# Hybrid transformer layer: mLSTM and attention branches, gated convolutional feed-forward

A Trainium2 kernel in Tile, and a series of changes to it. Each change is traced through the code, then its result is given.

The kernel streams weight chunks of [128, 2048] F32 in the order of `chunk_order`, loading most of them five steps ahead into a `raw` slot and splitting them two steps ahead into an F32R high part `wh` and a remainder `wl`. Every large product is three matmuls into PSUM: high by high, high by low and low by high. Steps `qm` to `gb` build the mLSTM and attention branches per group, `wa`, `wb` and `wo` merge them into the first layer norm, and the interleaved `up` and `dn` steps form the gated feed-forward block and the second norm. Most steps' PSUM results are evacuated in the next step by `elem_work`, which places weight splits at the `None` entries of the work list and runs any that remain after it. Pools are opened and closed along the step loop to reuse SBUF, and the framework derives all semaphores and slot releases from the accesses to tiles.

## The inputs

The reference program's inputs, by name, type and shape:

~~~text
x: float32 [1, 256, 1024]
w_in: float32 [1, 1024, 9224]
b_in: float32 [1, 9224]
conv_qk: float32 [1, 4, 2048]
mlstm_norm: float32 [1, 1024]
rel_bias: float32 [32, 8]
w_branch_a: float32 [1, 1024, 1024]
w_branch_b: float32 [1, 1024, 1024]
w_out: float32 [1, 1024, 1024]
ln1_g: float32 [1, 1024]
ln1_b: float32 [1, 1024]
w_up: float32 [1, 1024, 5632]
conv_ffn: float32 [1, 3, 5632]
w_down: float32 [1, 2816, 1024]
ln2_g: float32 [1, 1024]
ln2_b: float32 [1, 1024]
~~~

## The kernel

This version passes the check below. Parts that the changes do not touch are left out, as marked.

~~~python
import math
from contextlib import ExitStack
import numpy as np
import concourse.bass as bass
import concourse.tile as tile
from concourse import mybir
from concourse._compat import with_exitstack
F32 = mybir.dt.float32
F32R = mybir.dt.float32r
BF16 = mybir.dt.bfloat16
AF = mybir.ActivationFunctionType
ALU = mybir.AluOpType
PSUM = bass.MemoryType.PSUM
DRAM = bass.MemoryType.DRAM
P = 128
S = 256
D = 1024
KT = D // P
NG = 4
D_FF = 2816
NF = D_FF // P
NB = 32
REL_MAX = 128
ALPHA = 2.0 ** 0.25
EPS = 1e-5
ATT_SCALE = 128.0 ** -0.5
NEG = -1.0e30
LTOE = 384
WCOLS = KT * 264 + 64
V_BQM, V_BKM, V_BQB, V_BKB, V_BVB, V_BGA, V_BGB = 0, 8, 16, 24, 32, 40, 48
V_CQK, V_NORM, V_LN1G, V_LN1B, V_CFF = 56, 120, 128, 136, 144
NV = V_CFF + 3 * 2 * NF
O_QM, O_KM, O_VM, O_O, O_I, O_F = 0, 1024, 2048, 3072, 4096, 4100
O_QB, O_KB, O_VB, O_GA, O_GB = 4104, 5128, 6152, 7176, 8200
def chunk_order():
    order = [("o", c) for c in range(4)]
    for g in range(NG):
        order += [("qm", g), ("qb", g), ("km", g), ("kb", g), ("vm", g), ("vb", g), ("ga", g), ("gb", g)]
    for c in range(4):
        order += [("wa", c), ("wb", c)]
    order += [("wo", c) for c in range(4)]
    order += [("up", i) for i in range(4)]
    for d in range(8):
        order += [("dn", d), ("up", 2 * d + 4), ("up", 2 * d + 5)]
    order += [("up", 20), ("up", 21), ("dn", 8), ("dn", 9), ("dn", 10)]
    assert sum(k == "up" for k, _ in order) == NF and sum(k == "dn" for k, _ in order) == NF // 2
    return order
def shift(kind, i):
    if kind in ("vm", "vb", "o"):
        return 48
    if kind in ("wa", "wb"):
        return 56
    if kind == "dn":
        return 40
    return 0 if kind == "wo" else 16
class Kernel:
    def __init__(self, ctx, tc, wst, wif, xt, x, vec, rows, bif, rel, ident, onehot, out):
        self.ctx, self.tc, self.nc = ctx, tc, tc.nc
        self.wst, self.wif_d, self.xt_d, self.x_d, self.vec_d = wst, wif, xt, x, vec
        self.rows_d, self.bif_d, self.rel_d = rows, bif, rel
        self.ident_d, self.onehot_d, self.out = ident, onehot, out
        self.order = chunk_order()
        self.raw, self.w, self.extra = {}, {}, {}
        self.evac, self.side_pe, self.side_elem, self.mixed = {}, {}, {}, {}
    def load(self, s):
        if s >= len(self.order):
            return
        t = self.stream.tile([P, 2048], F32, tag="raw", name=f"raw{s}", bufs=3)
        self.nc.sync.dma_start(t, self.wst[s])
        self.raw[s] = t
    def split_into(self, wh, wl, raw):
        self.nc.scalar.copy(wh, raw)
        self.nc.vector.tensor_sub(wl, raw, wh.bitcast(F32))
    def split(self, s):
        for f in self.split_parts(s):
            f()
    def split_parts(self, s):
        if s >= len(self.order) or s in self.w:
            return []
        raw = self.raw.pop(s)
        if s in self.extra:
            wh, wl = self.extra.pop(s)
            a = 8
        else:
            wh = self.stream.tile([P, WCOLS], F32R, tag="wh", name=f"wh{s}", bufs=3)
            wl = self.stream.tile([P, WCOLS], F32R, tag="wl", name=f"wl{s}", bufs=3)
            a = shift(*self.order[s])
        e, z, n, _ = odd(*self.order[s])
        wh, wl = (t[:, a - e:a + 2048 + z] for t in (wh, wl))
        edges = sorted({0, 256 if e else 0, 1024, 2048 - n, 2048})
        cuts = [(*(t[:, self.col(s, b):self.col(s, b) + d - b] for t in (wh, wl)), raw[:, b:d])
                for b, d in zip(edges, edges[1:])]
        self.w[s] = (wh, wl)
        return [lambda c=c: self.split_into(*c) for c in cuts]
    def col(self, s, c):
        e, z, n, _ = odd(*self.order[s])
        return c + (e if c >= 256 else 0) + (z if c >= 2048 - n else 0)
    def mm3(self, ps, ah, al, bh, bl, start, stop, first=None):
        mm = self.nc.tensor.matmul
        mm(ps, ah if first is None else first, bh, start=start, stop=False)
        mm(ps, ah, bl, start=False, stop=False)
        mm(ps, al, bh, start=False, stop=stop)
    def mm_feat(self, s, ps, xh, xl, mid=None):
        wh, wl = self.w.pop(s)
        _, _, n, first = odd(*self.order[s])
        ks = list(range(KT))
        for i, j in enumerate((1, 0) if first and n == P else (0, 1)):
            if i and mid:
                mid()
            js = ks[-1:] + ks[:-1] if first and 256 - n <= j * P else ks
            for k in js:
                a = self.col(s, k * 256 + j * P)
                self.mm3(ps[:, j, :], wh[:, a:a + P], wl[:, a:a + P], xh[:, k, :], xl[:, k, :], k == js[0],
                         k == js[-1])
    def mm_tok(self, s, ps, xh, xl, toks=(0, 1), kouter=False, ks=range(KT), first=None):
        todo = [(k, t) for k in ks for t in toks] if kouter else [(k, t) for t in toks for k in ks]
        for k, t in todo:
            c = slice(t * P, (t + 1) * P)
            a = self.col(s, k * 256)
            wh, wl = (w[:, a:a + 256] for w in self.w[s])
            self.mm3(ps[t], xh[:, k, c], xl[:, k, c], wh, wl, k == 0, k == KT - 1,
                     first if (k, t) == todo[0] else None)
    def ps_main(self, name):
        return self.psum.tile([P, 2, 256], F32, tag="mm", name=name, bufs=3)
    def ps_side(self, shape, name):
        return self.psum.tile(shape, F32, tag="sd", name=name, bufs=5)
    def run(self):
        tc, nc, ctx = self.tc, self.nc, self.ctx
        const = ctx.enter_context(tc.tile_pool(name="const", bufs=1))
        self.stream = ctx.enter_context(tc.tile_pool(name="stream", bufs=3))
        self.psum = ctx.enter_context(tc.tile_pool(name="psum", bufs=1, space=PSUM))
        dram = ctx.enter_context(tc.tile_pool(name="dram", bufs=1, space=DRAM))
        self.const = const
        ctx.enter_context(tc.manual_schedule())
        y_cm = tc.tile_pool(name="y", bufs=1, side="right")
        yp = y_cm.__enter__()
        mix_cm = tc.tile_pool(name="mix", bufs=1)
        mp = mix_cm.__enter__()
        self.yp, self.mp = yp, mp
        pre_cm = tc.tile_pool(name="pre", bufs=1)
        self.xp = xp = pre_cm.__enter__()
        warm = xp.tile([P, 512], BF16, name="warm")
        nc.vector.memset(warm, 0.0)
        wps = self.ps_side([P, 512], "warm_ps")
        for i in range(8):
            nc.tensor.matmul(wps, warm[:, :P], warm, start=True, stop=True)
        xraw = xp.tile([P, KT, S], F32, tag="xraw", name="xraw")
        xth = mp.tile([P, KT, S], F32R, name="xth")
        xtl = mp.tile([P, KT, S], F32R, name="xtl")
        self.xth, self.xtl = xth, xtl
        bo = xp.tile([P, D], F32, name="bo")
        self.bvm = mp.tile([P, D], F32, name="bvm")
        bif = xp.tile([P, 8], F32, name="bif")
        ident = const.tile([P, P], F32, name="ident")
        vec = const.tile([P, NV], F32, name="vec")
        rel = xp.tile([NB, 8], F32, name="rel")
        onehot = xp.tile([NB, LTOE], F32, name="onehot")
        self.wif = xp.tile([P, KT, 8], F32, name="wif")
        self.xfirst = mp.tile([P, P + 16], F32R, name="xfirst")[:, 16:]
        sga = yp.tile([P, KT, S], F32, name="sga")
        self.sg = {"ga": sga, "gb": yp.tile([P, KT, S], F32, name="sgb")}
        self.yah = yp.tile([P, KT, S], F32R, name="yah")
        self.yal = yp.tile([P, KT, S], F32R, name="yal")
        self.ybh = yp.tile([P, KT, S], F32R, name="ybh")
        self.ybl = yp.tile([P, KT, S], F32R, name="ybl")
        self.sigo = sigo = mp.tile([P, 2, D], F32, name="sigo")
        self.ident, self.vec = ident, vec
        raw = [self.stream.tile([P, 2048], F32, tag="raw", name=f"raw{s}", bufs=3) for s in range(2)]
        raw += [self.sg["gb"].rearrange("p k s -> p (k s)"), sigo.rearrange("p k s -> p (k s)")]
        whl = [tuple(self.stream.tile([P, WCOLS], F32R, tag=n, name=f"{n}{s}", bufs=3) for n in ("wh", "wl"))
               for s in (0, 2, 3)]
        whl.insert(1, tuple(t.rearrange("p k s -> p (k s)") for t in (self.yah, self.yal)))
        whl[2], whl[3] = (tuple(t[:, 48:48 + KT * 264] for t in whl[s]) for s in (2, 3))
        brow = sga[0:1, :, :].rearrange("p k s -> p (k s)")
        dma = nc.sync.dma_start
        cut = [(k // 4, slice(k % 4 * 512, k % 4 * 512 + 512)) for k in range(KT)]
        pieces = {0: 1, 1: 1, 2: 1, 3: 1, 4: 2, 6: 2}
        for k, (s, c) in enumerate(cut):
            dma(xraw[:, k], self.xt_d[:, k])
            for t in (2, 3, s) if k < 2 else (2, s, 3):
                if t == s:
                    dma(raw[s][:, c], self.wst[s, :, c])
                elif k in pieces:
                    d = slice(k * 256, (k + pieces[k]) * 256)
                    dma(raw[t][:, d], self.wst[t, :, d])
                if t == 3 and k == 0:
                    dma(self.wif, self.wif_d)
            if k == 3:
                dma(brow.rearrange("p (a d) -> p a d", a=2), self.rows_d[0:2, :].unsqueeze(0))
                dma(bif, self.bif_d.to_broadcast([P, 8]))
        nc.gpsimd.partition_broadcast(bo, brow[:, 0:D])
        nc.gpsimd.partition_broadcast(self.bvm, brow[:, D:2 * D])
        for t, d in ((rel, self.rel_d), (onehot, self.onehot_d), (ident, self.ident_d), (vec, self.vec_d)):
            nc.gpsimd.dma_start(t, d)
        v3 = [t.rearrange("p (k f) -> p k f", k=KT) for t in whl[3]]
        for k, (s, c) in enumerate(cut):
            self.split_into(xth[:, k], xtl[:, k], xraw[:, k])
            if k == 0:
                nc.gpsimd.tensor_copy(self.xfirst, xth[:, 0, 0:P])
            n = pieces.get(k, 0)
            d = slice(k * 256, (k + n) * 256)
            if n:
                self.split_into(whl[2][0][:, d], whl[2][1][:, d], raw[2][:, d])
            if k >= 2:
                self.split_into(whl[s][0][:, c], whl[s][1][:, c], raw[s][:, c])
            if k == 0:
                self.split_into(v3[0][:, :, 256:264], v3[1][:, :, 256:264], self.wif)
            if n:
                self.split_into(*(t[:, k:k + n, 0:256] for t in v3),
                                raw[3][:, d].rearrange("p (k f) -> p k f", k=n))
            if k < 2:
                self.split_into(whl[s][0][:, c], whl[s][1][:, c], raw[s][:, c])
        rh, rl = (xp.tile([NB, 8], F32R, name=f"rel{n}") for n in "hl")
        oneh = self.ybl.rearrange("p k s -> p (k s)")[0:NB, 0:LTOE]
        self.split_into(rh, rl, rel)
        nc.scalar.copy(oneh, onehot)
        self.step_o(whl, bo)
        for s in range(4, 9):
            if s == 7:
                self.split(4)
            self.load(s)
        g = nc.gpsimd
        self.hl = {n: (mp.tile([P, 2, S], F32R, name=n + "h"), mp.tile([P, 2, S], F32R, name=n + "l"))
                   for n in ("qm", "km", "kb")}
        self.qb = [mp.tile([P, 2, P], d, name=f"qb{n}") for n, d in (("h", F32R), ("l", F32R), ("f", F32))]
        self.kbf = mp.tile([P, 2, P], F32, name="kbf")
        self.vb = [mp.tile([P, S], d, name=f"vb{n}") for n, d in (("h", F32R), ("l", F32R), ("f", F32))]
        self.vmh = mp.tile([P, 2, 258], F32R, name="vmh")
        self.vml = mp.tile([P, 2, 258], F32R, name="vml")
        g.memset(self.vmh[:, :, 256:258].bitcast(F32), 1.0)
        g.memset(self.vml[:, :, 256:258].bitcast(F32), 0.0)
        self.cbuf = mp.tile([P, 2, S + 3], F32, name="cbuf")
        g.memset(self.cbuf[:, :, 0:3], 0.0)
        self.nM = mp.tile([P, S], F32, name="nM")
        self.nMb = mp.tile([P, S], F32, name="nMb")
        self.toe = mp.tile([P, 2, S], F32, name="toe")
        self.cv = {n: mp.tile([P, 2, S], F32, name="cv" + n) for n in ("qm", "km")}
        self.ones4 = xp.tile([4, 2 * S], F32, name="ones4")
        g.memset(self.ones4[:, 0:S], 1.0)
        g.memset(self.ones4[:, S:2 * S], 0.0)
        self.mhalf = const.tile([P, 2], F32, name="mhalf")
        g.memset(self.mhalf, -0.5)
        N = len(self.order)
        self.start_g = {}
        for s, (kind, i) in enumerate(self.order):
            if kind == "qm":
                self.start_g[i] = s
        self.pst = {}
# ... lines 249 to 252 left out
        self.bands = [dram.tile([2, P * LTOE], F32, name=f"band{i}") for i in range(NG)]
        self.table = dram.tile([8, LTOE], F32, name="table")
        self.mrows = dram.tile([4, S], F32, name="mrows")
        att_cm = tc.tile_pool(name="att", bufs=1)
        post_cm = tc.tile_pool(name="post", bufs=1)
        mg_cm = tc.tile_pool(name="merged", bufs=1)
        ffn_cm = tc.tile_pool(name="ffn", bufs=1)
        ahead_cm = tc.tile_pool(name="ahead", bufs=1, side="right")
        first = {k: self.order.index((k, 0)) for k in ("wa", "wo", "up")}
        for f in self.side_pe.pop(3) + [self.gate_sums] + self.o_sums:
            f()
        self.split(5)
        for s, (kind, i) in list(enumerate(self.order))[4:]:
            if s == 10:
                pre_cm.__exit__(None, None, None)
                self.open_att(att_cm.__enter__())
            if s == first["wa"]:
                self.elem_work(s)
                att_cm.__exit__(None, None, None)
                mix_cm.__exit__(None, None, None)
                self.open_post(post_cm.__enter__())
                mg = mg_cm.__enter__()
                self.mgh = mg.tile([P, KT, S], F32R, name="mgh")
                self.mgl = mg.tile([P, KT, S], F32R, name="mgl")
            if s == first["wo"]:
                self.elem_work(s)
                y_cm.__exit__(None, None, None)
                zp = ahead_cm.__enter__()
                for j in range(2):
                    self.extra[first["up"] + j] = tuple(
                        zp.tile([P, 2112], F32R, name=f"ahead{n}{j}") for n in "hl")
            if s == first["up"]:
                self.elem_work(s)
                mg_cm.__exit__(None, None, None)
                self.fp = ffn_cm.__enter__()
                self.fp.tile([P, 24], F32, name="gap")
            late = s == first["up"]
            self.elem_work(s, [] if late else self.split_parts(s + 2))
            self.load(s + 5)
            if s in (first["wo"], first["wo"] + 1):
                self.split(s + 4)
            getattr(self, "step_" + kind)(s, i)
            for f in self.side_pe.pop(s, []):
                f()
            if late:
                self.split(s + 2)
        self.finish()
        ahead_cm.__exit__(None, None, None)
        ffn_cm.__exit__(None, None, None)
        post_cm.__exit__(None, None, None)
    def elem_work(self, s, split=()):
        work = self.evac.pop(s - 1, [])
        work = (list(work) if isinstance(work, (list, tuple)) else [work]) + self.side_elem.pop(s, [])
        work = self.mixed.pop(s, lambda w: w)(work)
        split = list(split)
        for f in work:
            if f is not None:
                f()
            elif split:
                split.pop(0)()
        for f in split:
            f()
    def open_att(self, ap):
        self.ap = ap
        self.pt = [(ap.tile([P, 2, P], F32R, name=f"pth{i}"), ap.tile([P, 2, P], F32R, name=f"ptl{i}"),
                    ap.tile([P, P], F32, name=f"ptf{i}")) for i in range(2)]
    def copy_band(self, g):
        self.nc.gpsimd.dma_start(self.bands[g].rearrange("h (p c) -> h p c", p=P),
                                 self.table[2 * g:2 * g + 2, :].unsqueeze(1).to_broadcast([2, P, LTOE]))
    def load_band(self, g):
        src = self.bands[g][:, 127:127 + P * (LTOE - 1)].rearrange("h (p c) -> p h c", c=LTOE - 1)
        self.nc.gpsimd.dma_start(self.toe, src[:, :, 0:S])
    def step_o(self, whl, bo):
        nc = self.nc
        mm = nc.tensor.matmul
        banks = [[self.ps_side([P, 512], f"ps_o0{t}") for t in "ab"]]
        banks += [[t.rearrange("p a b -> p (a b)")[:, 0:n] for t in (self.ps_main(f"ps_o{c}a"),
# ... lines 330 to 332 left out
        def rows(k):
            a, b = (t[:, k % 4 * 512:k % 4 * 512 + 512] for t in whl[k // 4])
            for i, n in ((1, 256), (2, 264), (0, 0)) if k < 2 else ((1, 256), (0, 0), (2, 264)):
                yield (banks[i], *((t[:, k * n:k * n + n] for t in whl[i + 1]) if i else (a, b)))
        for k in range(KT):
            def go(ps, x, w, start, stop):
                for t in range(2):
                    mm(ps[t], x[:, k, t * P:(t + 1) * P], w, start=start and k == 0, stop=stop and k == KT - 1)
            for ps, wh, wl in rows(k):
                go(ps, self.xth, wh, True, False)
                go(ps, self.xtl, wh, False, False)
                go(ps, self.xth, wl, False, True)
        cols = [slice(0, 512), slice(512, 768), slice(768, D)]
        def add(i, t):
            c = cols[i]
            nc.vector.tensor_add(self.sigo[:, t, c], banks[i][t][:, 0:c.stop - c.start], bo[:, c])
        def sig(i):
            so = self.sigo[:, :, cols[i]]
            nc.scalar.activation(so, so, AF.Sigmoid)
        self.o_sums = [lambda i=i, t=t: add(i, t) for i in (2, 1) for t in range(2)]
        self.evac[3] = [lambda t=t: add(0, t) for t in range(2)] + [None, None]
        self.side_elem.setdefault(5, []).extend([lambda i=i: sig(i) for i in range(3)])
    def step_conv(self, s, n, g):
        nc = self.nc
        ps = self.ps_main(f"ps_{n}{g}")
        self.mm_feat(s, ps, self.xth, self.xtl)
        vb = (V_BQM if n == "qm" else V_BKM) + 2 * g
        ct = (0 if n == "qm" else 8) + 2 * g
        buf, cv = self.cbuf, self.cv[n]
        vec = self.vec
        def tap(t, j):
            c = V_CQK + t * 16 + ct + j
            return vec[:, c:c + 1]
        def taps():
            for j in range(2):
# ... lines 368 to 370 left out
            for t in (2, 1, 0):
                for j in range(2):
                    nc.vector.scalar_tensor_tensor(cv[:, j, :], buf[:, j, t:t + S], tap(t, j), cv[:, j, :],
                                                   op0=ALU.mult, op1=ALU.add)
        def act():
            for m in ("qm", "km"):
                nc.scalar.activation(self.cv[m], self.cv[m], AF.Silu)
            for m in ("qm", "km"):
                self.split_into(*self.hl[m], self.cv[m])
        self.evac[s] = [taps, None, None, act] if n == "km" else [taps]
    def step_qm(self, s, g, *a):
        self.step_conv(s, "qm", g)
    def step_km(self, s, g, *a):
        self.step_conv(s, "km", g)
    def step_qb(self, s, g, *a):
        ps = self.ps_main(f"ps_qb{g}")
        self.mm_feat(s, ps, self.xth, self.xtl)
        h, l, f = self.qb
        self.evac[s] = lambda: self.split_heads(ps, V_BQB + 2 * g, slice(P, S), h, l, f)
    def step_kb(self, s, g, *a):
        ps = self.ps_main(f"ps_kb{g}")
        self.mm_feat(s, ps, self.xth, self.xtl)
        h, l = self.hl["kb"]
        self.evac[s] = lambda: self.split_heads(ps, V_BKB + 2 * g, slice(0, S), h, l, self.kbf)
# ... lines 395 to 404 left out
    def step_vm(self, s, g, *a):
# ... lines 406 to 408 left out
        tmp = self.mp.tile([P, 2, 256], F32, tag="vtmp", name=f"vtmp{g}")
        def add():
            row = self.bvm[:, g * 256:(g + 1) * 256].unsqueeze(1).to_broadcast([P, 2, 256])
            nc.vector.tensor_add(tmp, ps, row)
        def cut():
            self.split_into(self.vmh[:, :, 0:256], self.vml[:, :, 0:256], tmp)
        self.evac[s] = [add, cut]
    def step_vb(self, s, g, *a):
        nc = self.nc
        ps = self.ps_main(f"ps_vb{g}")
        self.mm_tok(s, [ps[:, 0, :], ps[:, 1, :]], self.xth, self.xtl)
        h, l, f = self.vb
        def evac():
            self.split_into(h, l, ps[:, 0, :])
            nc.scalar.copy(f, ps[:, 1, :])
        self.evac[s] = evac
# ... lines 425 to 428 left out
        def evac():
            for j in range(2):
                b = self.vec[:, voff + 2 * g + j:voff + 2 * g + j + 1]
                nc.scalar.activation(self.sg[n][:, 2 * g + j, :], ps[:, j, :], AF.Identity, bias=b)
        self.evac[s] = evac
    def step_ga(self, s, g, *a):
        self.step_gate(s, "ga", g, V_BGA)
    def step_gb(self, s, g, *a):
        self.step_gate(s, "gb", g, V_BGB)
    def rel_bias_expand(self, rel, onehot):
        nc = self.nc
        st = {}
        def pe():
            ps = self.ps_side([8, LTOE], "ps_rel")
            for i, r in enumerate(rel):
                nc.tensor.matmul(ps, r, onehot, start=i == 0, stop=i == 1)
            st["ps"] = ps
        def elem():
            ev = self.xp.tile([8, LTOE], F32, name="ev")
            nc.vector.tensor_scalar(ev, st["ps"], 1.0 / ATT_SCALE, None, op0=ALU.mult)
            nc.vector.memset(ev[:, 256:LTOE], NEG)
            nc.gpsimd.dma_start(self.table, ev)
            self.copy_band(0)
            self.load_band(0)
        self.side_pe.setdefault(3, []).append(pe)
        self.side_elem.setdefault(4, []).append(elem)
    def gates_schedule(self, bif):
# ... lines 456 to 458 left out
        def e0():
            gt = mp.tile([P, 2, 8], F32, name="gt")
            for t in range(2):
                v.tensor_add(gt[:, t, :], self.psg[t][:, 256:264], bif)
            st["gt"] = gt
        def p0():
            ps = self.ps_side([4, 2, S], "ps_gt")
            for w in range(2):
                for t in range(2):
                    nc.tensor.transpose(ps[:, w, t * P:(t + 1) * P], st["gt"][:, t, 4 * w:4 * w + 4], self.ident)
            st["ps"] = ps
        def e1():
            ps = st["ps"]
            big = mp.tile([P, KT, S], F32, tag="xraw", name="gates")
# ... lines 473 to 478 left out
        def e1b():
            fs, t1, F, G, M, nFM, nM = st["g"]
            one = self.ones4[:, 0:S]
            v.scalar_tensor_tensor(fs, fs, 0.0, t1, op0=ALU.min, op1=ALU.subtract)
            v.tensor_tensor_scan(F, one, fs, 0.0, op0=ALU.mult, op1=ALU.add)
        def e1c():
            fs, t1, F, G, M, nFM, nM = st["g"]
            v.tensor_sub(G, st["ps"][:, 0, :], F)
            v.tensor_tensor_scan(M, self.ones4[:, S:2 * S], G, 0.0, op0=ALU.max, op1=ALU.max)
        def e1d():
            fs, t1, F, G, M, nFM, nM = st["g"]
            v.tensor_scalar(self.nM[0:4, :], M, -1.0, None, op0=ALU.mult)
            v.scalar_tensor_tensor(nFM, F, -1.0, M, op0=ALU.mult, op1=ALU.subtract)
            st.update(G=G, nFM=nFM)
            nc.sync.dma_start(self.mrows, self.nM[0:4, :])
        def p1():
            ps = self.ps_side([P, 2, 2, 4], "ps_gc")
            for w, n in enumerate(("G", "nFM")):
                for t in range(2):
                    nc.tensor.transpose(ps[:, w, t, :], st[n][:, t * P:(t + 1) * P], self.ident[0:4, 0:4])
            st["gc"] = ps
        def e2():
            self.gcol = self.const.tile([P, 2, 4], F32, name="gcol")
            self.floor = self.const.tile([P, 2, 4], F32, name="floor")
            nc.scalar.copy(self.gcol, st["gc"][:, 0])
            self.floor_exp = lambda: nc.scalar.activation(self.floor, st["gc"][:, 1], AF.Exp)
# ... lines 505 to 511 left out
    def group_schedule(self, g):
# ... lines 513 to 516 left out
        def row_m():
            nc.sync.dma_start(self.nMb, self.mrows[g:g + 1, :].to_broadcast([P, S]))
# ... lines 519 to 528 left out
        def el_w():
            if g == 0:
                self.gate_cols()
            wt = self.ap.tile([P, 3, P], F32, tag="wt", name=f"wt{g}")
# ... lines 533 to 538 left out
        def el_s():
# ... lines 540 to 543 left out
            sph = self.ap.tile([P, 3, P], F32R, tag="sph", name=f"sph{g}")
            spl = self.ap.tile([P, 3, P], F32R, tag="spl", name=f"spl{g}")
# ... lines 546 to 548 left out
        def el_s2():
            sph, spl = st["sp"]
            v.tensor_sub(spl, st["spf"], sph.bitcast(F32))
# ... lines 552 to 560 left out
        def el_n1():
            mv = self.ap.tile([P, 2, 2], F32, tag="mv", name=f"mv{g}")
            den = self.ap.tile([P, 2], F32, tag="den", name=f"den{g}")
            scl = self.ap.tile([P, 2], F32, tag="scl", name=f"scl{g}")
            yt = self.ap.tile([P, 2, S], F32, tag="yt", name=f"yt{g}")
            bs = self.ap.tile([P, 2, 6], F32, tag="bs", name=f"bs{g}")
            n = st["n"]
            T = range(2)
# ... lines 569 to 591 left out
        def el_n2():
            yt, scl = st["yt"], st["scl"]
            v.tensor_mul(scl, scl, st["den"])
            for t in range(2):
                a.activation(yt[:, t, :], yt[:, t, :], AF.Copy, scale=scl[:, t:t + 1])
        def pe_y():
            psy = self.ps_side([P, 2, S], f"psy{g}")
            for j in range(2):
                for t in range(2):
                    nc.tensor.transpose(psy[:, j, t * P:(t + 1) * P], st["yt"][:, t, j * P:(j + 1) * P], self.ident)
            st["psy"] = psy
        def el_y():
            for j in range(2):
                c = 2 * g + j
                gain = self.vec[:, V_NORM + c:V_NORM + c + 1]
                a.activation(self.yah[:, c, :], st["psy"][:, j, :], AF.Copy, scale=gain)
                v.scalar_tensor_tensor(self.yal[:, c, :], st["psy"][:, j, :], gain, self.yah[:, c, :].bitcast(F32),
                                       op0=ALU.mult, op1=ALU.subtract)
        def pe_l(i):
            qh, ql, qf = self.qb
            kh, kl = self.hl["kb"]
            ps = self.ps_side([P, 2, S], f"psl{g}_{i}")
            self.mm3(ps[:, 1, :], qh[:, i, :], ql[:, i, :], kh[:, i, :], kl[:, i, :], True, True)
            nc.tensor.matmul(ps[:, 0, 0:P], qf[:, i, :], self.kbf[:, i, :], start=True, stop=True)
            st["l", i] = ps
        def el_l(i):
            h = 2 * g + i
            ps = st["l", i]
            lg = self.ap.tile([P, 3, P], F32, tag="lg", name=f"lg{h}", bufs=2)
            mx = self.ap.tile([P, 2], F32, tag="mx", name=f"mx{h}", bufs=2)
            sm = self.ap.tile([P, 2], F32, tag="sm", name=f"sm{h}", bufs=2)
# ... lines 623 to 630 left out
        def el_e(i):
            seg, mx, sm = st["m", i]
            for t, (o, p, tb) in enumerate(seg):
                a.activation(o, o, AF.Exp, bias=mx[:, t:t + 1], accum_out=sm[:, t:t + 1])
        def el_l2(i):
            seg, mx, sm = st["m", i]
            v.reciprocal(sm, sm)
            for t, (o, p, tb) in enumerate(seg):
                v.tensor_scalar(o, o, sm[:, t:t + 1], None, op0=ALU.mult)
        def pe_t(i):
            ps = self.ps_side([P, 3, P], f"pst{g}_{i}")
            for k in range(3):
                nc.tensor.transpose(ps[:, k, :], st["p", i][:, k, :], self.ident)
            st["t", i] = ps
        def el_t(i):
            th, tl, tf = self.pt[i]
            ps = st["t", i]
            self.split_into(th, tl, ps[:, 0:2, :])
            a.copy(tf, ps[:, 2, :])
# ... lines 650 to 661 left out
        def el_o():
            ps = st["o"]
            for i in range(2):
                h = 2 * g + i
                bias = self.vec[:, V_BVB + h:V_BVB + h + 1]
                a.activation(self.ybh[:, h, :], ps[:, i, :], AF.Identity, bias=bias)
                v.scalar_tensor_tensor(self.ybl[:, h, :], ps[:, i, :], bias, self.ybh[:, h, :].bitcast(F32),
                                       op0=ALU.add, op1=ALU.subtract)
        def at(where, k, f):
            where.setdefault(b + k, []).append(f)
# ... lines 672 to 697 left out
    def open_post(self, pp):
        nc = self.nc
        self.pp = pp
        self.xtok = pp.tile([P, 2, D], F32, name="xtok")
        nc.gpsimd.dma_start(self.xtok, self.x_d.rearrange("(t p) d -> p t d", p=P))
        self.load_ln_rows(0)
        self.x1 = pp.tile([P, 2, D], F32, name="x1")
        self.x1h = pp.tile([P, KT, S], F32R, name="x1h")
        self.x1l = pp.tile([P, KT, S], F32R, name="x1l")
    def load_ln_rows(self, i):
        self.lnrow = []
        for j in range(2):
            t = self.pp.tile([P, D], F32, tag=f"lnrow{j}", name=f"lnrow{i}{j}")
            self.nc.gpsimd.dma_start(t, self.rows_d[2 + 2 * i + j:3 + 2 * i + j, :].to_broadcast([P, D]))
            self.lnrow.append(t)
# ... lines 713 to 716 left out
        def evac():
            ga = self.sg["ga"][:, 2 * c:2 * c + 2, :]
            nc.scalar.activation(ga, ga, AF.Sigmoid)
            nc.vector.tensor_mul(ga, ps, ga)
# ... lines 721 to 735 left out
    def step_wo(self, s, c, *a):
# ... lines 737 to 744 left out
        w0 = s - c
        def mm(t, cc, ks=range(KT)):
            self.mm_tok(w0 + cc, [self.dst[0][cc], self.dst[1][cc]], self.mgh, self.mgl, toks=(t,), ks=ks)
        def pre(t, cols, bank):
            self.ln_part(self.st[t], self.xtok[:, t, :], self.acc[t][bank], cols)
# ... lines 750 to 756 left out
            def evac():
                pre(0, (512, 1024), 1)
                self.ln_scale(self.st[0])
                self.x1_tok(0)
# ... lines 761 to 776 left out
            def evac():
                pre(1, (768, 1024), 2)
                self.ln_scale(self.st[1])
                self.x1_tok(1)
            self.evac[s] = evac
    def ln_tiles(self, name):
        pp = self.pp
        return {"r": pp.tile([P, D], F32, tag="lnr", name="r" + name, bufs=2),
                "bs": pp.tile([P, 3, 6], F32, tag="lnbs", name="bs" + name, bufs=2),
                "mv": pp.tile([P, 2], F32, tag="lnmv", name="mv" + name, bufs=2),
                "rs": pp.tile([P, 1], F32, tag="lnrs", name="rs" + name, bufs=2), "n": 0}
    def ln_part(self, st, res, acc, cols):
        v = self.nc.vector
        c = slice(*cols)
        v.scalar_tensor_tensor(st["r"][:, c], res[:, c], ALPHA, acc, op0=ALU.mult, op1=ALU.add)
        v.bn_stats(st["bs"][:, st["n"], :], st["r"][:, c])
        st["n"] += 1
    def ln_scale(self, st):
        nc, v = self.nc, self.nc.vector
        v.bn_aggr(st["mv"], st["bs"][:, 0:st["n"], :].rearrange("p a b -> p (a b)"))
        v.tensor_scalar(st["rs"], st["mv"][:, 1:2], EPS, None, op0=ALU.add)
        nc.gpsimd.tensor_tensor(st["rs"], st["rs"], self.mhalf[:, 0:1], op=ALU.pow)
    def ln_apply(self, out, st, cols):
        self.ln_center(st, cols)
        self.ln_gain(out, st, cols)
    def ln_center(self, st, cols):
        v = self.nc.vector
        for c in cols:
            v.scalar_tensor_tensor(st["r"][:, c], st["r"][:, c], st["mv"][:, 0:1], self.lnrow[0][:, c],
                                   op0=ALU.subtract, op1=ALU.mult)
    def ln_gain(self, out, st, cols):
        v = self.nc.vector
        for c in cols:
            v.scalar_tensor_tensor(out[:, c], st["r"][:, c], st["rs"], self.lnrow[1][:, c],
                                   op0=ALU.mult, op1=ALU.add)
    def x1_tok(self, t):
        for h in range(2):
            self.ln_apply(self.x1[:, t, :], self.st[t], [slice(h * 512 + q * 256, h * 512 + q * 256 + 256)
                                                         for q in range(2)])
    def x1_transpose(self, t, h):
        ps = self.ps_main(f"ps_t{t}{h}").rearrange("p a b -> p (a b)")
        for k in range(4):
            kk = 4 * h + k
            self.nc.tensor.transpose(ps[:, k * P:(k + 1) * P], self.x1[:, t, kk * P:(kk + 1) * P], self.ident)
        self.pst[t, h] = ps
    def x1_split(self, t, h):
        k = slice(4 * h, 4 * h + 4)
        tk = slice(t * P, (t + 1) * P)
        self.split_into(self.x1h[:, k, tk], self.x1l[:, k, tk],
                        self.pst.pop((t, h)).rearrange("p (a b) -> p a b", a=4))
    def step_up(self, s, i, *a):
# ... lines 828 to 830 left out
        if i < 2:
            for k in range(KT):
                if i == 0 and k == KT - 1:
                    self.x1_transpose(1, 0)
                for j in range(2):
                    self.mm_tok(s - i + j, [self.pt_up[j][:, t, :] for t in range(2)], self.x1h, self.x1l,
                                toks=(i,), ks=(k,))
            if i == 0:
                def trans():
                    self.x1_transpose(1, 1)
                    for h in range(2):
                        self.x1_split(1, h)
                self.side_pe.setdefault(s, []).append(trans)
                return
            del self.w[s - 1], self.w[s]
            tu = self.fp.tile([P, 2, 2, S], F32, name="tu")
            def copy():
                for j in range(2):
                    self.nc.scalar.copy(tu[:, j], self.pt_up[j])
            def back():
                for j in range(2):
                    ps = self.ps_side([P, 2, S], f"ps_upT{j}")
                    for f in range(2):
                        for t in range(2):
                            self.nc.tensor.transpose(ps[:, f, t * P:(t + 1) * P], tu[:, j, t, f * P:(f + 1) * P],
                                                     self.ident)
                    self.pt_up[j] = ps
            self.evac[s] = copy
            self.back = back
            self.up_parts = [self.up_evac(j, lambda j=j: self.pt_up[j]) for j in range(2)]
            return
        ps = self.ps_main(f"ps_up{i}")
        self.mm_feat(s, ps, self.x1h, self.x1l, self.back if i == 2 else None)
        conv, gate = self.up_evac(i, lambda: ps)
        parts = [conv, None, None, gate]
        if i == 2:
            (a0, b0), (a1, b1) = self.up_parts
            parts = [a0, a1, conv, b0, None, None, b1, gate]
        self.evac[s] = parts
    def up_evac(self, i, get_ps):
        v, act, pp = self.nc.vector, self.nc.scalar, self.fp
        st = {}
        def tap(t, j):
            c = V_CFF + t * 2 * NF + j * NF + i
            return self.vec[:, c:c + 1]
        def conv():
            ps = get_ps()
            cu = st["cu"] = pp.tile([P, 2, S], F32, tag="cu", name=f"cu{i}", bufs=3)
            for j in range(2):
                act.activation(cu[:, j, :], ps[:, j, :], AF.Copy, scale=tap(2, j))
            for t in (1, 0):
                o = 2 - t
                for j in range(2):
                    v.scalar_tensor_tensor(cu[:, j, o:], ps[:, j, :S - o], tap(t, j), cu[:, j, o:],
                                           op0=ALU.mult, op1=ALU.add)
        def gate():
            cu = st["cu"]
            hh = pp.tile([P, S], F32R, tag="hh", name=f"hh{i}", bufs=6)
            hl = pp.tile([P, S], F32R, tag="hlo", name=f"hl{i}", bufs=6)
            act.activation(cu[:, 0, :], cu[:, 0, :], AF.Silu)
            v.tensor_mul(cu[:, 0, :], cu[:, 0, :], cu[:, 1, :])
            self.split_into(hh, hl, cu[:, 0, :])
            self.hid[i] = (hh, hl)
            if i == 5:
                self.load_ln_rows(1)
        return [conv, gate]
    def step_dn(self, s, d, *a):
        if d == 0:
# ... lines 899 to 902 left out
            self.quarter = self.ps_side([P, 256], "ffn12")
        def mm(dd, kk, t, ps, cols, fresh=0):
            w = [x.rearrange("p (k f) -> p k f", k=2)[:, kk, slice(*cols)] for x in self.w[s - d + dd]]
            k = 2 * dd + kk
            hh, hl = (x[:, t * P:(t + 1) * P] for x in self.hid[k])
            self.mm3(ps, hh, hl, w[0], w[1], k == fresh, k == NF - 1)
        def part(t, q):
            ps, cols = self.acc[t][q]
            self.ln_part(self.st[t], self.x1[:, t, :], ps, cols)
        d0 = NF // 2 - 3
        if d < d0:
            for kk in range(2):
                for t in range(2):
                    for ps, cols in self.acc[t]:
                        mm(d, kk, t, ps, cols)
            self.w.pop(s)
            return
        ks = [(d0 + i, kk) for i in range(3) for kk in range(2)]
        (p0, c0), (p1, c1) = self.acc[1]
        if d == d0:
            for k in ks:
                for q in self.acc[0]:
                    mm(*k, 0, *q)
            self.evac[s] = [lambda: part(0, 0), lambda: part(0, 1), lambda: self.ln_scale(self.st[0]),
                            lambda: self.ln2_out(0)]
        else:
            if d == d0 + 1:
                for k in ks:
                    mm(*k, 1, p0, c0)
                self.evac[s] = [lambda: part(1, 0)]
            else:
                for k in ks:
                    mm(*k, 1, p1[:, 0:256], (512, 768))
                for k in ks:
                    mm(*k, 1, self.quarter, (768, D), 2 * d0)
    def ln2_out(self, t):
        nc, st = self.nc, self.st[t]
        r, mv, rs = st["r"], st["mv"], st["rs"]
        def store(a, b):
            nc.sync.dma_start(self.out[0, t * P:(t + 1) * P, a:b], r[:, a:b])
        if t == 0:
            for h in range(2):
                self.ln_apply(r, st, [slice(h * 512 + q, h * 512 + q + 256) for q in (0, 256)])
                store(h * 512, h * 512 + 512)
            return
        self.ln_center(st, [slice(0, 256), slice(256, 512), slice(512, D)])
        for c in (slice(0, 384), slice(384, 768), slice(768, D)):
            self.ln_gain(r, st, [c])
            store(c.start, c.stop)
    def finish(self):
        ps = self.acc[1][1][0]
        st, x = self.st[1], self.x1[:, 1, :]
        self.ln_part(st, x, ps[:, 0:256], (512, 768))
        c = slice(768, D)
        v = self.nc.vector
        v.scalar_tensor_tensor(st["r"][:, c], x[:, c], ALPHA, ps[:, 256:512], op0=ALU.mult, op1=ALU.add)
        v.tensor_add(st["r"][:, c], st["r"][:, c], self.quarter)
        v.bn_stats(st["bs"][:, st["n"], :], st["r"][:, c])
        st["n"] += 1
        self.ln_scale(self.st[1])
        self.ln2_out(1)
@with_exitstack
def tile_hybrid_layer(ctx, tc, *args):
    Kernel(ctx, tc, *args).run()
def odd(kind, i):
    if kind == "kb":
        return 0, 8, 128, False
    if kind == "ga" and i < NG - 1:
        return 0, 8, 128, True
    if (kind, i) == ("up", 2):
        return 0, 8, 256, True
    if (kind, i) in (("vb", 3), ("up", 0), ("up", 1)):
        return 8, 0, 0, False
    return 0, 0, 0, False
_INS = ["wst", "wif", "xt", "x", "vec", "rows", "bif", "rel", "ident", "onehot"]
def _buckets(n):
    half = NB // 2
    nf = np.maximum(n, half).astype(np.float32)
    large = half + (np.log(nf / np.float32(half)) / math.log(REL_MAX / half) * (NB - half)).astype(np.int32)
    return np.where(n < half, n, np.minimum(large, NB - 1))
def _layout(w_in, b_in, conv_qk, mlstm_norm, rel_bias, w_branch_a, w_branch_b, w_out, ln1_g, ln1_b, w_up, conv_ffn,
            w_down, ln2_g, ln2_b, x):
    def cols(w, off, n=256):
        return w[:, off:off + n].reshape(KT, P, n).transpose(1, 0, 2).reshape(P, KT * n)
# ... lines 987 to 1002 left out
    def col(a):
        return a.reshape(-1, P).T
# ... lines 1005 to 1022 left out
def kernel(**inputs):
# ... lines 1024 to 1030 left out
    for name in _INS:
        a = np.ascontiguousarray(lay[name])
        arrays[f"in_{name}_dram"] = a
        args.append(nc.dram_tensor(f"in_{name}_dram", a.shape, mybir.dt.from_np(a.dtype), kind="ExternalInput").ap())
    args.append(nc.dram_tensor("out_0_dram", (1, S, D), F32, kind="ExternalOutput").ap())
# ... lines 1036 to 1040 left out
~~~

## The check

Each version is built for the chip and then run in the instruction-level simulator with its race detector on. The run must end, and the outputs must be finite and agree with the reference within bounds. A version can fail by a data race (a PSUM bank conflict among them), a semaphore race, a deadlock, NaN or inf, wrong values, a read of memory that it has not written, or a refusal by the build. The simulator fills memory that was never written with NaN and refuses most reads of bytes that still belong to an earlier tile. Tile gives a tile its slot at its first write; tiles of one tag take their slots in the order in which the code first writes them, while other ready work may be reordered; a deadlock over slots is found when the kernel is built.

## Change 1, to the kernel above

~~~diff
--- before.py
+++ after.py
@@ -65,9 +65,18 @@
     def load(self, s):
         if s >= len(self.order):
             return
-        t = self.stream.tile([P, 2048], F32, tag="raw", name=f"raw{s}", bufs=3)
+        if self.by_dma(s):
+            t = self.rawx[self.order[s][1] % 3][:, 16:2064]
+        else:
+            t = self.stream.tile([P, 2048], F32, tag="raw", name=f"raw{s}", bufs=3)
         self.nc.sync.dma_start(t, self.wst[s])
         self.raw[s] = t
+    def by_dma(self, s):
+        kind, i = self.order[s]
+        return kind == "up" and i >= 6
+    def split_in_place(self, nh, raw):
+        self.nc.scalar.activation(nh, raw, AF.Copy, scale=-1.0)
+        self.nc.gpsimd.dma_start(raw, nh.bitcast(F32), accum_op=ALU.add)
     def split_into(self, wh, wl, raw):
         self.nc.scalar.copy(wh, raw)
         self.nc.vector.tensor_sub(wl, raw, wh.bitcast(F32))
@@ -87,7 +96,7 @@
             a = shift(*self.order[s])
         e, z, n, _ = odd(*self.order[s])
         wh, wl = (t[:, a - e:a + 2048 + z] for t in (wh, wl))
-        edges = sorted({0, 256 if e else 0, 1024, 2048 - n, 2048})
+        edges = sorted({0, 256 if e else 0, 2048 if self.order[s][0] == "up" and self.order[s][1] >= 6 else 1024, 2048 - n, 2048})
         cuts = [(*(t[:, self.col(s, b):self.col(s, b) + d - b] for t in (wh, wl)), raw[:, b:d])
                 for b, d in zip(edges, edges[1:])]
         self.w[s] = (wh, wl)
@@ -100,7 +109,7 @@
         mm(ps, ah if first is None else first, bh, start=start, stop=False)
         mm(ps, ah, bl, start=False, stop=False)
         mm(ps, al, bh, start=False, stop=stop)
-    def mm_feat(self, s, ps, xh, xl, mid=None):
+    def mm_feat(self, s, ps, xh, xl, mid=None, neg=None):
         wh, wl = self.w.pop(s)
         _, _, n, first = odd(*self.order[s])
         ks = list(range(KT))
@@ -110,8 +119,14 @@
             js = ks[-1:] + ks[:-1] if first and 256 - n <= j * P else ks
             for k in js:
                 a = self.col(s, k * 256 + j * P)
-                self.mm3(ps[:, j, :], wh[:, a:a + P], wl[:, a:a + P], xh[:, k, :], xl[:, k, :], k == js[0],
-                         k == js[-1])
+                ah, al, bh, bl = wh[:, a:a + P], wl[:, a:a + P], xh[:, k, :], xl[:, k, :]
+                if neg is None:
+                    self.mm3(ps[:, j, :], ah, al, bh, bl, k == js[0], k == js[-1])
+                else:
+                    mm = self.nc.tensor.matmul
+                    mm(ps[:, j, :], ah, bh, start=k == js[0], stop=False)
+                    mm(ps[:, j, :], al, neg[:, k, :], start=False, stop=False)
+                    mm(ps[:, j, :], ah, bl, start=False, stop=k == js[-1])
     def mm_tok(self, s, ps, xh, xl, toks=(0, 1), kouter=False, ks=range(KT), first=None):
         todo = [(k, t) for k in ks for t in toks] if kouter else [(k, t) for t in toks for k in ks]
         for k, t in todo:
@@ -258,6 +273,7 @@
         mg_cm = tc.tile_pool(name="merged", bufs=1)
         ffn_cm = tc.tile_pool(name="ffn", bufs=1)
         ahead_cm = tc.tile_pool(name="ahead", bufs=1, side="right")
+        late_cm = tc.tile_pool(name="late", bufs=1, side="right")
         first = {k: self.order.index((k, 0)) for k in ("wa", "wo", "up")}
         for f in self.side_pe.pop(3) + [self.gate_sums] + self.o_sums:
             f()
@@ -286,6 +302,13 @@
                 mg_cm.__exit__(None, None, None)
                 self.fp = ffn_cm.__enter__()
                 self.fp.tile([P, 24], F32, name="gap")
+            if s == first["up"] + 2:
+                ahead_cm.__exit__(None, None, None)
+                self.lp = late_cm.__enter__()
+                self.lp.tile([P, 16], F32, name="gap2")
+                self.x1n = self.lp.tile([P, KT, S], F32R, name="x1n")
+                self.rawx = [self.lp.tile([P, 2112], F32, name=f"rawx{i}") for i in range(3)]
+                self.lp.tile([P, 48], F32, name="gap3")
             late = s == first["up"]
             self.elem_work(s, [] if late else self.split_parts(s + 2))
             self.load(s + 5)
@@ -297,7 +320,7 @@
             if late:
                 self.split(s + 2)
         self.finish()
-        ahead_cm.__exit__(None, None, None)
+        late_cm.__exit__(None, None, None)
         ffn_cm.__exit__(None, None, None)
         post_cm.__exit__(None, None, None)
     def elem_work(self, s, split=()):
@@ -860,9 +883,11 @@
             self.up_parts = [self.up_evac(j, lambda j=j: self.pt_up[j]) for j in range(2)]
             return
         ps = self.ps_main(f"ps_up{i}")
-        self.mm_feat(s, ps, self.x1h, self.x1l, self.back if i == 2 else None)
+        self.mm_feat(s, ps, self.x1h, self.x1l, self.back if i == 2 else None, self.x1n if self.by_dma(s) else None)
         conv, gate = self.up_evac(i, lambda: ps)
         parts = [conv, None, None, gate]
+        if i == 4:
+            parts += [lambda: self.nc.scalar.activation(self.x1n, self.x1h.bitcast(F32), AF.Copy, scale=-1.0)]
         if i == 2:
             (a0, b0), (a1, b1) = self.up_parts
             parts = [a0, a1, conv, b0, None, None, b1, gate]
@@ -887,8 +912,12 @@
             cu = st["cu"]
             hh = pp.tile([P, S], F32R, tag="hh", name=f"hh{i}", bufs=6)
             hl = pp.tile([P, S], F32R, tag="hlo", name=f"hl{i}", bufs=6)
-            act.activation(cu[:, 0, :], cu[:, 0, :], AF.Silu)
-            v.tensor_mul(cu[:, 0, :], cu[:, 0, :], cu[:, 1, :])
+            neg = -1.0 if i >= 6 else 1.0
+            act.activation(cu[:, 0, :], cu[:, 0, :], AF.Silu, scale=neg)
+            if i >= 6:
+                v.scalar_tensor_tensor(cu[:, 0, :], cu[:, 0, :], neg, cu[:, 1, :], op0=ALU.mult, op1=ALU.mult)
+            else:
+                v.tensor_mul(cu[:, 0, :], cu[:, 0, :], cu[:, 1, :])
             self.split_into(hh, hl, cu[:, 0, :])
             self.hid[i] = (hh, hl)
             if i == 5:
~~~

The change loads later `up` chunks into new `rawx` tiles of a `late` pool, adds `x1n`, `by_dma` and `split_in_place`, and alters `mm_feat` and `gate` for `i >= 6`. Two things are to be checked: whether the signs of `wh` and `wl` from `split_parts` match those `mm_feat` and `gate` assume, and whether `rawx` and `x1n` occupy released space and are written before each read.

`split_parts` still ends in `split_into`, so for `i >= 6` `wh` is a copy of `raw` and `wl` is `raw - wh`; `split_in_place` is called nowhere. `mm_feat` adds `ah` by `bh`, `al` by `neg` and `ah` by `bl`, with `neg` holding `-x1h`. The two `ah` terms stay positive, and only the small `wl` term changes sign. `conv` is linear in `ps`, so `cu` holds +a and +b. `gate` then forms Silu(-a) · (-1) · b = a·σ(-a)·b in place of a·σ(a)·b; at a = 2 the factor is 0.24 for 1.76. The turned `wl` term is a second fault, but of the size of a rounding remainder. The gate's fault is as large as the value and decides.

The `late` tiles take 64 + 8192 + 3·8448 + 192 = 33792 bytes per partition, exactly the four `ahead` tiles, which the first two `up` steps read last. `x1n` is written in the step after `up` 4, and each `rawx` load precedes its split. Memory holds; 16 of the 22 hidden chunks are wrong, and every output sums over them.

Verdict: it gives wrong values.

Result: the version gave wrong values.

~~~text
output 0 (1, 256, 1024): relative error 8.005e-01 (under 2e-2 is asked for); farthest at (0, 70, 567): 5.426111698150635 for -23.655149459838867
~~~

## Change 2, to the kernel above

This one passes the check and is taken as given; some later changes start from it.

~~~diff
--- before.py
+++ after.py
@@ -139,11 +139,10 @@
         self.yp, self.mp = yp, mp
         pre_cm = tc.tile_pool(name="pre", bufs=1)
         self.xp = xp = pre_cm.__enter__()
-        warm = xp.tile([P, 512], BF16, name="warm")
-        nc.vector.memset(warm, 0.0)
         wps = self.ps_side([P, 512], "warm_ps")
+        one = nc.const_aps.tensor(1.0, [P, 512], BF16)
         for i in range(8):
-            nc.tensor.matmul(wps, warm[:, :P], warm, start=True, stop=True)
+            nc.tensor.matmul(wps, one[:, :P], one, start=True, stop=True)
         xraw = xp.tile([P, KT, S], F32, tag="xraw", name="xraw")
         xth = mp.tile([P, KT, S], F32R, name="xth")
         xtl = mp.tile([P, KT, S], F32R, name="xtl")
~~~

## Change 3, to the kernel above

This one passes the check and is taken as given; a later change starts from it.

~~~diff
--- before.py
+++ after.py
@@ -71,6 +71,10 @@
     def split_into(self, wh, wl, raw):
         self.nc.scalar.copy(wh, raw)
         self.nc.vector.tensor_sub(wl, raw, wh.bitcast(F32))
+    def split_by_dma(self, wh, wl, raw):
+        self.nc.scalar.copy(wh, raw)
+        self.nc.scalar.activation(wl, raw, AF.Copy, scale=-1.0)
+        self.nc.gpsimd.dma_start(wl, raw, accum_op=ALU.add)
     def split(self, s):
         for f in self.split_parts(s):
             f()
~~~

## Change 4, on top of change 3

~~~diff
--- before.py
+++ after.py
@@ -95,7 +95,9 @@
         cuts = [(*(t[:, self.col(s, b):self.col(s, b) + d - b] for t in (wh, wl)), raw[:, b:d])
                 for b, d in zip(edges, edges[1:])]
         self.w[s] = (wh, wl)
-        return [lambda c=c: self.split_into(*c) for c in cuts]
+        kind, i = self.order[s]
+        how = self.split_by_dma if kind == "up" and i >= 6 else self.split_into
+        return [lambda c=c: how(*c) for c in cuts]
     def col(self, s, c):
         e, z, n, _ = odd(*self.order[s])
         return c + (e if c >= 256 else 0) + (z if c >= 2048 - n else 0)
~~~

The change makes `split_parts` use `split_by_dma` rather than `split_into` for `up` chunks with `i >= 6`. Two things are to be checked: whether `dma_start(wl, raw, accum_op=ALU.add)` is accepted with an F32 source and an F32R destination and leaves `raw - wh` in `wl`, and whether that DMA is ordered before the matmuls' reads of `wl` and the reuse of the `raw` slot.

The DMA is issued by `nc.gpsimd`. The Trainium skill, in "DMA: Bandwidth & Descriptors", ties both per-element accumulation and a cast to that software path and counts any write to a float32r destination as a cast, so F32 into F32R with `accum_op=ALU.add` is legal there. Before it, one ScalarE instruction writes `raw` to `wh` as F32R and a second writes `raw` times -1.0 to `wl`, also F32R: the same magnitudes rounded into the same dtype, hence `-wh`. Adding `raw` leaves `raw - wh`.

For `up` with `i >= 6`, `odd` gives zeros, so `edges` is 0, 1024, 2048: two DMAs on disjoint halves of `wl`, each naming every element once, and no other DMA touches those bytes. The DMA's accesses to `wl` and `raw` are tracked like any others. It waits for the activation, and `mm_feat`, two steps later, waits for its full completion. The `raw` slot passes from chunk s+2 to chunk s+5 only after the DMA has read it. Ahead of the DMA stand the load of `raw`, ScalarE's write and, for that write, the `wl` slot of chunk s-1, whose matmuls are already issued; none of these waits for the DMA, so no circle forms.

Verdict: it passes the check.

Result: the version passed the check.

## Change 5, to the kernel above

~~~diff
--- before.py
+++ after.py
@@ -87,7 +87,7 @@
             a = shift(*self.order[s])
         e, z, n, _ = odd(*self.order[s])
         wh, wl = (t[:, a - e:a + 2048 + z] for t in (wh, wl))
-        edges = sorted({0, 256 if e else 0, 1024, 2048 - n, 2048})
+        edges = sorted({0, 256 if e else 0, 2048 if self.order[s][0] == "up" and self.order[s][1] >= 6 else 1024, 2048 - n, 2048})
         cuts = [(*(t[:, self.col(s, b):self.col(s, b) + d - b] for t in (wh, wl)), raw[:, b:d])
                 for b, d in zip(edges, edges[1:])]
         self.w[s] = (wh, wl)
~~~

The change removes the cut at column 1024 for `up` chunks with `i >= 6`, so that `split_parts` splits each of them in one piece. Two things are to be checked: whether the remaining `edges` and `col` still map all 2048 columns of `raw` contiguously into `wh` and `wl`, and whether `elem_work` issues a one-element `split` list in a workable order against its `None` places.

For `up` with `i >= 6`, `odd` returns `0, 0, 0, False`. The set becomes 0, 0, 2048, 2048 - 0 and 2048, which sorts to [0, 2048], so `zip` yields one pair. `col(s, 0)` is 0, and the cut is `t[:, 0:2048]` of the views that start at column 16, against `raw[:, 0:2048]`. `mm_feat` reads column `k * 256 + j * P` through the same `col`, which adds nothing when e and z are 0. All 2048 columns are written where they are read.

The split of an `up` chunk with `i >= 6` is issued two steps before its matmuls. Mostly the step before that was an `up`, whose list is `[conv, None, None, gate]`: the first `None` pops the one split, the second finds `split` empty and falls through, and `gate` follows. For `up` 20 the step before was `dn` 7, which is below `d0 = 8` and leaves no list, so the closing `for f in split` runs it. Each split therefore runs exactly once, ahead of its matmuls, and its read of `raw` still comes before `load(s + 5)` needs that slot.

Verdict: it passes the check.

Result: the version passed the check.

## Change 6, on top of change 2

~~~diff
--- before.py
+++ after.py
@@ -87,7 +87,7 @@
             a = shift(*self.order[s])
         e, z, n, _ = odd(*self.order[s])
         wh, wl = (t[:, a - e:a + 2048 + z] for t in (wh, wl))
-        edges = sorted({0, 256 if e else 0, 1024, 2048 - n, 2048})
+        edges = sorted({0, 256 if e else 0, 2048 if self.order[s][0] == "up" and self.order[s][1] >= 6 else 1024, 2048 - n, 2048})
         cuts = [(*(t[:, self.col(s, b):self.col(s, b) + d - b] for t in (wh, wl)), raw[:, b:d])
                 for b, d in zip(edges, edges[1:])]
         self.w[s] = (wh, wl)
@@ -172,19 +172,19 @@
         whl[2], whl[3] = (tuple(t[:, 48:48 + KT * 264] for t in whl[s]) for s in (2, 3))
         brow = sga[0:1, :, :].rearrange("p k s -> p (k s)")
         dma = nc.sync.dma_start
+        nc.gpsimd.dma_start(self.wif, self.wif_d)
         cut = [(k // 4, slice(k % 4 * 512, k % 4 * 512 + 512)) for k in range(KT)]
-        pieces = {0: 1, 1: 1, 2: 1, 3: 1, 4: 2, 6: 2}
-        for k, (s, c) in enumerate(cut):
-            dma(xraw[:, k], self.xt_d[:, k])
-            for t in (2, 3, s) if k < 2 else (2, s, 3):
-                if t == s:
+        for k in range(0, KT, 2):
+            d = slice(k * 256, k * 256 + 512)
+            dma(xraw[:, k:k + 2], self.xt_d[:, k:k + 2])
+            dma(raw[2][:, d], self.wst[2, :, d])
+            for t in (3, k, k + 1) if k == 0 else (k, 3, k + 1):
+                if t == 3:
+                    dma(raw[3][:, d], self.wst[3, :, d])
+                else:
+                    s, c = cut[t]
                     dma(raw[s][:, c], self.wst[s, :, c])
-                elif k in pieces:
-                    d = slice(k * 256, (k + pieces[k]) * 256)
-                    dma(raw[t][:, d], self.wst[t, :, d])
-                if t == 3 and k == 0:
-                    dma(self.wif, self.wif_d)
-            if k == 3:
+            if k == 2:
                 dma(brow.rearrange("p (a d) -> p a d", a=2), self.rows_d[0:2, :].unsqueeze(0))
                 dma(bif, self.bif_d.to_broadcast([P, 8]))
         nc.gpsimd.partition_broadcast(bo, brow[:, 0:D])
@@ -192,23 +192,25 @@
         for t, d in ((rel, self.rel_d), (onehot, self.onehot_d), (ident, self.ident_d), (vec, self.vec_d)):
             nc.gpsimd.dma_start(t, d)
         v3 = [t.rearrange("p (k f) -> p k f", k=KT) for t in whl[3]]
-        for k, (s, c) in enumerate(cut):
-            self.split_into(xth[:, k], xtl[:, k], xraw[:, k])
+        r3 = raw[3].rearrange("p (k f) -> p k f", k=KT)
+        for k, n in ((0, 1), (1, 1), (2, 2), (4, 2), (6, 2)):
+            ks = slice(k, k + n)
+            d = slice(k * 256, (k + n) * 256)
+            two = (*(t[:, d] for t in whl[2]), raw[2][:, d])
+            if k == 0:
+                nc.vector.tensor_copy(two[0], two[2])
+            self.split_into(xth[:, ks], xtl[:, ks], xraw[:, ks])
             if k == 0:
                 nc.gpsimd.tensor_copy(self.xfirst, xth[:, 0, 0:P])
-            n = pieces.get(k, 0)
-            d = slice(k * 256, (k + n) * 256)
-            if n:
-                self.split_into(whl[2][0][:, d], whl[2][1][:, d], raw[2][:, d])
-            if k >= 2:
-                self.split_into(whl[s][0][:, c], whl[s][1][:, c], raw[s][:, c])
-            if k == 0:
+                nc.vector.tensor_sub(two[1], two[2], two[0].bitcast(F32))
                 self.split_into(v3[0][:, :, 256:264], v3[1][:, :, 256:264], self.wif)
-            if n:
-                self.split_into(*(t[:, k:k + n, 0:256] for t in v3),
-                                raw[3][:, d].rearrange("p (k f) -> p k f", k=n))
-            if k < 2:
-                self.split_into(whl[s][0][:, c], whl[s][1][:, c], raw[s][:, c])
+            else:
+                self.split_into(*two)
+            three = [lambda: self.split_into(*(t[:, ks, 0:256] for t in v3), r3[:, ks])]
+            one = [lambda s=s, c=c: self.split_into(whl[s][0][:, c], whl[s][1][:, c], raw[s][:, c])
+                   for s, c in cut[ks]]
+            for f in three + one if k < 2 else one[:1] + three + one[1:]:
+                f()
         rh, rl = (xp.tile([NB, 8], F32R, name=f"rel{n}") for n in "hl")
         oneh = self.ybl.rearrange("p k s -> p (k s)")[0:NB, 0:LTOE]
         self.split_into(rh, rl, rel)
~~~

The change regroups the opening loads into pairs of `k`, moves the `self.wif` load to the gpsimd queue, reorders the opening splits, and splits later `up` chunks in one piece. Two things are to be checked: whether the loop over `t` loads every column of `raw[0]`, `raw[1]` and `raw[3]`, and whether `nc.vector.tensor_copy(two[0], two[2])` leaves the same high part as `split_into`.

`cut` has eight entries: 0 to 3 are the 512-column quarters of `raw[0]`, 4 to 7 those of `raw[1]`. The inner loop uses the number 3 both as the mark for chunk 3 and as an index into `cut`. For k = 0 the tuple is (3, 0, 1), for k = 4 (4, 3, 5), for k = 6 (6, 3, 7). For k = 2 it is (2, 3, 3): `k + 1` equals the mark, so `raw[3][:, 512:1024]` is loaded twice and `cut[3]` never. `raw[3]` and `raw[1]` are complete, but columns 1536 to 2047 of `raw[0]` are written by no line. In the split loop the pass (2, 2) takes `cut[2:4]`. Its last call, `one[1:]`, is `split_into` with s = 0 and columns 1536 to 2048, and `nc.scalar.copy` there reads bytes of `raw[0]` that nothing has filled.

`nc.vector.tensor_copy(two[0], two[2])` writes F32 into the F32R tile, and the later `tensor_sub` subtracts the bits stored in `two[0]`. High plus remainder gives `raw` whichever engine rounded, so that place holds. The unfilled quarter ends the version.

Verdict: it reads memory that it has not written, or goes out of bounds.

Result: the version read memory that it had not written, or went out of bounds.

~~~text
RuntimeError: Attempt to read data for sbuf tensor raw0_105 (id: 25) accessed memory that's uninitialized
~~~

## Change 7, on top of change 2

~~~diff
--- before.py
+++ after.py
@@ -87,7 +87,7 @@
             a = shift(*self.order[s])
         e, z, n, _ = odd(*self.order[s])
         wh, wl = (t[:, a - e:a + 2048 + z] for t in (wh, wl))
-        edges = sorted({0, 256 if e else 0, 1024, 2048 - n, 2048})
+        edges = sorted({0, 256 if e else 0, 2048 if self.order[s][0] == "up" and self.order[s][1] >= 6 else 1024, 2048 - n, 2048})
         cuts = [(*(t[:, self.col(s, b):self.col(s, b) + d - b] for t in (wh, wl)), raw[:, b:d])
                 for b, d in zip(edges, edges[1:])]
         self.w[s] = (wh, wl)
@@ -172,19 +172,19 @@
         whl[2], whl[3] = (tuple(t[:, 48:48 + KT * 264] for t in whl[s]) for s in (2, 3))
         brow = sga[0:1, :, :].rearrange("p k s -> p (k s)")
         dma = nc.sync.dma_start
+        nc.gpsimd.dma_start(self.wif, self.wif_d)
         cut = [(k // 4, slice(k % 4 * 512, k % 4 * 512 + 512)) for k in range(KT)]
-        pieces = {0: 1, 1: 1, 2: 1, 3: 1, 4: 2, 6: 2}
-        for k, (s, c) in enumerate(cut):
-            dma(xraw[:, k], self.xt_d[:, k])
-            for t in (2, 3, s) if k < 2 else (2, s, 3):
-                if t == s:
+        for k in range(0, KT, 2):
+            d = slice(k * 256, k * 256 + 512)
+            dma(xraw[:, k:k + 2], self.xt_d[:, k:k + 2])
+            dma(raw[2][:, d], self.wst[2, :, d])
+            for t in ("three", k, k + 1) if k == 0 else (k, "three", k + 1):
+                if t == "three":
+                    dma(raw[3][:, d], self.wst[3, :, d])
+                else:
+                    s, c = cut[t]
                     dma(raw[s][:, c], self.wst[s, :, c])
-                elif k in pieces:
-                    d = slice(k * 256, (k + pieces[k]) * 256)
-                    dma(raw[t][:, d], self.wst[t, :, d])
-                if t == 3 and k == 0:
-                    dma(self.wif, self.wif_d)
-            if k == 3:
+            if k == 2:
                 dma(brow.rearrange("p (a d) -> p a d", a=2), self.rows_d[0:2, :].unsqueeze(0))
                 dma(bif, self.bif_d.to_broadcast([P, 8]))
         nc.gpsimd.partition_broadcast(bo, brow[:, 0:D])
@@ -192,23 +192,25 @@
         for t, d in ((rel, self.rel_d), (onehot, self.onehot_d), (ident, self.ident_d), (vec, self.vec_d)):
             nc.gpsimd.dma_start(t, d)
         v3 = [t.rearrange("p (k f) -> p k f", k=KT) for t in whl[3]]
-        for k, (s, c) in enumerate(cut):
-            self.split_into(xth[:, k], xtl[:, k], xraw[:, k])
+        r3 = raw[3].rearrange("p (k f) -> p k f", k=KT)
+        for k, n in ((0, 1), (1, 1), (2, 2), (4, 2), (6, 2)):
+            ks = slice(k, k + n)
+            d = slice(k * 256, (k + n) * 256)
+            two = (*(t[:, d] for t in whl[2]), raw[2][:, d])
+            if k == 0:
+                nc.vector.tensor_copy(two[0], two[2])
+            self.split_into(xth[:, ks], xtl[:, ks], xraw[:, ks])
             if k == 0:
                 nc.gpsimd.tensor_copy(self.xfirst, xth[:, 0, 0:P])
-            n = pieces.get(k, 0)
-            d = slice(k * 256, (k + n) * 256)
-            if n:
-                self.split_into(whl[2][0][:, d], whl[2][1][:, d], raw[2][:, d])
-            if k >= 2:
-                self.split_into(whl[s][0][:, c], whl[s][1][:, c], raw[s][:, c])
-            if k == 0:
+                nc.vector.tensor_sub(two[1], two[2], two[0].bitcast(F32))
                 self.split_into(v3[0][:, :, 256:264], v3[1][:, :, 256:264], self.wif)
-            if n:
-                self.split_into(*(t[:, k:k + n, 0:256] for t in v3),
-                                raw[3][:, d].rearrange("p (k f) -> p k f", k=n))
-            if k < 2:
-                self.split_into(whl[s][0][:, c], whl[s][1][:, c], raw[s][:, c])
+            else:
+                self.split_into(*two)
+            three = [lambda: self.split_into(*(t[:, ks, 0:256] for t in v3), r3[:, ks])]
+            one = [lambda s=s, c=c: self.split_into(whl[s][0][:, c], whl[s][1][:, c], raw[s][:, c])
+                   for s, c in cut[ks]]
+            for f in three + one if k < 2 else one[:1] + three + one[1:]:
+                f()
         rh, rl = (xp.tile([NB, 8], F32R, name=f"rel{n}") for n in "hl")
         oneh = self.ybl.rearrange("p k s -> p (k s)")[0:NB, 0:LTOE]
         self.split_into(rh, rl, rel)
~~~

The change pairs the opening loads, marking chunk 3 with `"three"`, moves the `self.wif` load to the gpsimd queue, reorders the opening splits, and splits later `up` chunks in one piece. Two things are to be checked: whether the loads and splits together cover every column of `raw[0]` to `raw[3]`, and whether `nc.vector.tensor_copy(two[0], two[2])` gives a high part consistent with the following `tensor_sub`.

The loop over k = 0, 2, 4, 6 gives `t` the values `k` and `k + 1`, so all eight entries of `cut` are loaded: four quarters of 512 columns for `raw[0]`, four for `raw[1]`. The string `"three"` equals no index, so `raw[3][:, d]` is loaded once per pass, and `raw[2][:, d]` too: 4 · 512 = 2048 columns each. The splits run over (0, 1), (1, 1), (2, 2), (4, 2), (6, 2), which cover k = 0 to 7 once. `two`, through `d`, and `three` and `one`, through `ks`, cover the same k, and the lambdas are called inside their own pass, so `ks` is current. `self.wif` fills columns 256 to 264 of every k of `v3` at k = 0; its split depends on the tile the gpsimd DMA writes, so it waits for that DMA.

At k = 0 `tensor_copy` writes columns 0 to 255 of the F32R high part on VectorE. `tensor_sub` then takes `two[2]` minus the stored `two[0]`, so the remainder belongs to that very rounding and the pair sums to `raw`. Later passes call `split_into(*two)`. The single cut of later `up` chunks spans 0 to 2048 and drops no column.

Verdict: it passes the check.

Result: the version passed the check.

## Change 8, to the kernel above

~~~diff
--- before.py
+++ after.py
@@ -887,8 +887,12 @@
             cu = st["cu"]
             hh = pp.tile([P, S], F32R, tag="hh", name=f"hh{i}", bufs=6)
             hl = pp.tile([P, S], F32R, tag="hlo", name=f"hl{i}", bufs=6)
-            act.activation(cu[:, 0, :], cu[:, 0, :], AF.Silu)
-            v.tensor_mul(cu[:, 0, :], cu[:, 0, :], cu[:, 1, :])
+            neg = -1.0 if i >= 6 else 1.0
+            act.activation(cu[:, 0, :], cu[:, 0, :], AF.Silu, scale=neg)
+            if i >= 6:
+                v.scalar_tensor_tensor(cu[:, 0, :], cu[:, 0, :], neg, cu[:, 1, :], op0=ALU.mult, op1=ALU.mult)
+            else:
+                v.tensor_mul(cu[:, 0, :], cu[:, 0, :], cu[:, 1, :])
             self.split_into(hh, hl, cu[:, 0, :])
             self.hid[i] = (hh, hl)
             if i == 5:
~~~

The change makes `gate`, for `i >= 6`, apply Silu with a scale of -1.0 and form the product with a `scalar_tensor_tensor` that multiplies by -1.0. Two things are to be checked: whether the sign of `cu` from `conv` makes the new expression equal the hidden value the reference expects, and whether the in-place `scalar_tensor_tensor` on `cu[:, 0, :]` is ordered after the activation and before `split_into`.

`mm_feat` multiplies `wh` and `wl` by `x1h` and `x1l` with no sign turned, and `conv` scales `ps` by `tap(2, j)` and adds the other taps, so `cu[:, 0, :]` holds +a and `cu[:, 1, :]` +b for every i. The Trainium skill, in "ScalarE: Activation LUTs", gives an activation as func(scale · in + bias), so `scale=neg` with -1.0 yields Silu(-a) = -a·σ(-a). The `scalar_tensor_tensor` multiplies this by -1.0 and by b, giving a·σ(-a)·b. The block needs a·σ(a)·b. Silu is not odd, so the two minus signs do not cancel: at a = 2 the factor is 0.24 for 1.76, at a = -2 it is -1.76 for -0.24.

The activation writes `cu[:, 0, :]`, the vector instruction reads and rewrites the same elements, and `split_into` reads them after; all three touch one tile, so each waits for the one before. The order holds and the value is wrong. Chunks 6 to 21 are 16 of 22, 2048 of the 2816 hidden features, and `step_dn` sums all of them into every column of the output.

Verdict: it gives wrong values.

Result: the version gave wrong values.

~~~text
output 0 (1, 256, 1024): relative error 8.005e-01 (under 2e-2 is asked for); farthest at (0, 70, 567): 5.425747394561768 for -23.655155181884766
~~~
